# A change to a kernel

A Trainium2 kernel in raw Bass. Each change is traced through the code before it is run; then its result is given, and at the end why.

## The inputs

From the reference program:

~~~python
D_MODEL = 1024
BATCH = 1
SEQ = 1024
DEPTH = 4
DEC_BATCH = 8
DEC_SEQ = 1
PAST_LEN = 2048
PAGE_SIZE = 128
N_MIXERS = 3
N_A_LAYERS = (DEPTH + 2) // 3
N_B_LAYERS = (DEPTH + 1) // 3
N_C_LAYERS = DEPTH // 3
A_HEADS = 8
A_NOPE = 64
A_ROPE = 32
A_QK = A_NOPE + A_ROPE
A_V = 64
A_Q_LORA = 384
A_KV_LORA = 256
A_WIDTH = A_HEADS * A_V
A_IN = A_Q_LORA + A_KV_LORA + A_ROPE + A_WIDTH
ROPE_THETA = 10000.0
Q_BLOCK = 128
B_EXPAND = 128
B_HEADS = D_MODEL // B_EXPAND
B_DK = B_EXPAND
B_WIDTH = D_MODEL
B_DV = B_WIDTH // B_HEADS
B_CHUNK = 64
C_WIDTH = D_MODEL
C_HEADS = 8
C_BW = C_WIDTH // C_HEADS
C_CONV = 4
C_GATE_C = 8.0
EPS = 1e-6
kernel_name = 'mla_hgrn2_rglru_hybrid_step'
~~~

The reference program's inputs, by name, type and shape:

~~~text
x_prompt: float32 [1, 1024, 1024]
x_sample: float32 [8, 1, 1024]
cache_ckv: float32 [2, 160, 128, 256]
cache_kpe: float32 [2, 160, 128, 32]
page_table: int32 [8, 16]
state_hgrn: float32 [1, 8, 8, 128, 128]
state_conv: float32 [1, 8, 3, 1024]
state_lru: float32 [1, 8, 1024]
norm_g: float32 [4, 1024]
mla_w_in: float32 [2, 1024, 1184]
mla_g_q_lora: float32 [2, 384]
mla_g_kv: float32 [2, 256]
mla_w_uq: float32 [2, 384, 768]
mla_w_ukv: float32 [2, 256, 1024]
mla_g_q: float32 [2, 96]
mla_g_k: float32 [2, 96]
mla_w_out: float32 [2, 512, 1024]
hgrn_w_in: float32 [1, 1024, 4096]
hgrn_lower_bounds: float32 [4, 1024]
hgrn_g_norm: float32 [1, 128]
hgrn_w_out: float32 [1, 1024, 1024]
rglru_w_in: float32 [1, 1024, 2048]
rglru_conv_w: float32 [1, 4, 1024]
rglru_conv_b: float32 [1, 1024]
rglru_w_a: float32 [1, 8, 128, 128]
rglru_b_a: float32 [1, 1024]
rglru_w_x: float32 [1, 8, 128, 128]
rglru_b_x: float32 [1, 1024]
rglru_L: float32 [1, 1024]
rglru_w_out: float32 [1, 1024, 1024]
~~~

## The kernel

This version passes the check below. Parts that the changes do not touch are left out, as marked.

~~~python
from contextlib import ExitStack
import concourse.bass as bass
import numpy as np
from concourse import mybir
F32 = mybir.dt.float32
I32 = mybir.dt.int32
ACT = mybir.ActivationFunctionType
ALU = mybir.AluOpType
AX = mybir.AxisListType
P = 128
D = 1024
KD = D // P
# ... lines 13 to 15 left out
NT = 3
TT = T // NT
# ... lines 18 to 20 left out
NOPE, ROPE, DV = 64, 32, 64
QK = NOPE + ROPE
QL, KVL = 384, 256
NQL, NKV = QL // P, KVL // P
# ... lines 25 to 31 left out
def wait(engine, sem, count):
    if not (isinstance(count, int) and count <= 0):
        engine.wait_ge(sem, count)
def tiles(n=NT):
    return [(t, slice(t * TT, (t + 1) * TT)) for t in range(n)]
# ... lines 37 to 39 left out
class Chip:
    def __init__(self, nc, ctx, dram):
        self.nc, self.dram = nc, dram
# ... lines 43 to 50 left out
        self.ps = ctx.enter_context(nc.psum_tensor("ps", [P, 8, 512], F32))
# ... lines 52 to 55 left out
def load_ln_exp(nc):
    nc.scalar.add_instruction(mybir.InstLoadActFuncSet(name=nc.get_next_instruction_name(),
                                                       engine=mybir.EngineType.Activation,
# ... lines 59 to 81 left out
    def sem(self, name):
        self.sems.append(self.nc.alloc_semaphore(name + self.tag))
        return self.sems[-1]
    def block(self):
        return self.ctx.enter_context(self.nc.Block())
class Norm:
# ... lines 88 to 99 left out
    def square(self, act, m, u):
        if not isinstance(m, int) or m >= 2:
# ... lines 102 to 112 left out
    def sum(self, pe):
        nc, c = self.c.nc, self.c
        for buf, sem, count in ((self.acc, self.accumulated, KD - 2), (self.sq[:, (KD - 1) % 2, :], self.squared, KD)):
            pe.wait_ge(sem, count)
            for t, cols in tiles():
                mm = nc.tensor.matmul(c.ps[:, t, 0:TT], c.ones[:, :], buf[:, cols],
                                      start=(buf is self.acc), stop=(buf is not self.acc))
        mm.then_inc(self.summed, 1)
    def root(self, act):
# ... lines 122 to 126 left out
        nc.scalar.activation(split_tiles(self.rstd[:, :]), c.ps[:, 0:NT, 0:TT], ACT.Ln,
# ... lines 128 to 142 left out
    nc, dram = c.nc, c.dram
# ... lines 144 to 179 left out
def streamed_projection(c, w, blocks, kt, src, drain, norm_layer=None):
    nc = c.nc
    with Stage(c) as st:
# ... lines 183 to 202 left out
        def _(pe):
            def one(m, u, landed, first=False):
                pe.wait_ge(w_landed[u], landed)
                if not first:
                    pe.wait_ge(drained, m - 1)
                for t, cols in tiles():
                    for k in range(kt):
                        mm = nc.tensor.matmul(c.ps[:, NT * u + t, 0:TT], ws[:, u, k, :], src[:, k, cols],
                                              start=(k == 0), stop=(k == kt - 1))
                mm.then_inc(summed, 1)
            for u in range(2):
                one(u, u, 16, first=True)
# ... lines 215 to 223 left out
        def _(dve):
            def one(m, u):
                dve.wait_ge(summed, m + 1)
                drain(m, c.ps[:, NT * u:NT * u + NT, 0:TT]).then_inc(drained, 1)
# ... lines 228 to 251 left out
def split_tiles(ap):
    return ap.rearrange("p (a t) -> p a t", a=NT)
def block_of(buf, m):
    return buf[:, bass.ds(m, 1), :].rearrange("p b (a t) -> p (b a) t", a=NT)
# ... lines 256 to 258 left out
class Mla:
    def __init__(self, st):
        self.z = st.sb("latents", [P, NQL + NKV + NG, T])
        self.cq = self.z[:, 0:NQL, :]
        self.ckv = self.z[:, NQL:NQL + NKV, :]
        self.gate = self.z[:, NQL + NKV:, :]
        self.trig = st.sb("trig", [P, T])
        self.kraw = st.sb("kraw", [P, T])
# ... lines 267 to 271 left out
def latent_norm(nc, c, engine, which, buf, n, width, gain, sq, rstd, s):
    if which == "scalar":
        for k in range(n):
            if k >= 2:
                engine.wait_ge(s["summed"], k - 1)
            nc.scalar.activation(sq[:, k % 2, :], buf[:, k, :], ACT.Square).then_inc(s["squared"], 1)
        engine.wait_ge(s["summed"], n)
        nc.scalar.activation(split_tiles(rstd[:, :]), c.ps[:, NT:2 * NT, 0:TT], ACT.Ln,
                             scale=1.0 / width, bias=c.eps()).then_inc(s["logged"], 1)
        engine.wait_ge(s["logged"], 1)
        nc.scalar.activation(rstd[:, :], rstd[:, :], ACT.Exp, scale=-0.5).then_inc(s["rstd"], 1)
    elif which == "tensor":
        for k in range(n):
            engine.wait_ge(s["squared"], k + 1)
            for t, cols in tiles():
                mm = nc.tensor.matmul(c.ps[:, NT + t, 0:TT], c.ones[:, :], sq[:, k % 2, cols],
                                      start=(k == 0), stop=(k == n - 1))
            mm.then_inc(s["summed"], 1)
    else:
        engine.wait_ge(s["rstd"], 1)
# ... lines 292 to 294 left out
def mla_latents(c, m, j):
    nc, dram = c.nc, c.dram
    with Stage(c) as st:
# ... lines 298 to 303 left out
        loads = st.sem("loads")
# ... lines 305 to 313 left out
        @block.sync
        def _(sp):
            sp.dma_start(wkpe[:, :, :], dram["w_kpe"][j]).then_inc(loads, 16)
            sp.dma_start(m.trig[:, :], dram["trig"]).then_inc(loads, 16)
            sp.dma_start(gql[:, :], dram["g_q_lora"][j]).then_inc(loads, 16)
            sp.dma_start(gkv[:, :], dram["g_kv"][j]).then_inc(loads, 16)
            sp.dma_start(m.wuv[:, :, :], dram["w_uv"][j]).then_inc(loads, 16)
            sp.wait_ge(sem_kv["done"], NKV)
            sp.dma_start(dram["o_ckv"][j], m.ckv).then_inc(stored, 16)
            sp.wait_ge(kpe_done, 1)
            sp.dma_start(dram["o_kpe"][j], m.kraw[NOPE:QK, :]).then_inc(stored, 16)
            sp.wait_ge(stored, 32)
        @block.tensor
        def _(pe):
            latent_norm(nc, c, pe, "tensor", m.ckv, NKV, KVL, gkv, sq, rstd[:, 0, :], sem_kv)
            pe.wait_ge(loads, 16 * 5)
            for t, cols in tiles():
                for k in range(KD):
                    mm = nc.tensor.matmul(c.ps[NOPE:P, t, 0:TT], wkpe[:, k, :], c.h[:, k, cols],
                                          start=(k == 0), stop=(k == KD - 1))
            mm.then_inc(kpe_summed, 1)
            pe.wait_ge(sem_kv["logged"], 1)
            latent_norm(nc, c, pe, "tensor", m.cq, NQL, QL, gql, sq, rstd[:, 1, :], sem_q)
            pe.wait_ge(sem_kv["done"], NKV)
            for tt in range(QT + 1):
                rows = P if tt < QT else NS
                if tt >= 2:
                    pe.wait_ge(v_drained, tt - 1)
                for k in range(NKV):
                    mm = nc.tensor.matmul(c.ps[0:rows, 6 + tt % 2, :], m.ckv[:, k, tt * P:tt * P + rows],
                                          m.wuv[:, k, :], start=(k == 0), stop=(k == NKV - 1))
                mm.then_inc(v_summed, 1)
        @block.scalar
        def _(act):
            load_ln_exp(nc)
            latent_norm(nc, c, act, "scalar", m.ckv, NKV, KVL, gkv, sq, rstd[:, 0, :], sem_kv)
            latent_norm(nc, c, act, "scalar", m.cq, NQL, QL, gql, sq, rstd[:, 1, :], sem_q)
            for tt in range(QT + 1):
                rows = P if tt < QT else NS
                act.wait_ge(v_summed, tt + 1)
                nc.scalar.activation(m.v[0:rows, tt, :], c.ps[0:rows, 6 + tt % 2, :], ACT.Copy) \
                  .then_inc(v_drained, 1)
            for k in range(NG):
                nc.scalar.activation(m.gate[:, k, :], m.gate[:, k, :], ACT.Silu)
        @block.vector
        def _(dve):
            dve.wait_ge(loads, 16 * 5)
            latent_norm(nc, c, dve, "vector", m.ckv, NKV, KVL, gkv, sq, rstd[:, 0, :], sem_kv)
            dve.wait_ge(kpe_summed, 1)
            nc.vector.tensor_tensor(split_tiles(rot[NOPE:QK, 0, :]), c.ps[NOPE:QK, 0:NT, 0:TT],
                                    split_tiles(m.trig[NOPE:QK, :]), ALU.mult).then_inc(kpe_parts, 1)
            nc.vector.tensor_tensor(split_tiles(rot[NOPE:QK, 1, :]), c.ps[QK:P, 0:NT, 0:TT],
                                    split_tiles(m.trig[QK:P, :]), ALU.mult).then_inc(kpe_parts, 1)
            dve.wait_ge(kpe_parts, 2)
            nc.vector.tensor_tensor(m.kraw[NOPE:QK, :], rot[NOPE:QK, 0, :], rot[NOPE:QK, 1, :],
                                    ALU.add).then_inc(kpe_done, 1)
            latent_norm(nc, c, dve, "vector", m.cq, NQL, QL, gql, sq, rstd[:, 1, :], sem_q)
def mla_prompt_attention(c, m, j, o_tok):
    nc, dram = c.nc, c.dram
    with Stage(c) as st:
        wq = st.sb("w_q", [P, 2, NQL, P])
        wk = st.sb("w_k", [P, 2, NKV, NOPE])
        q = st.sb("q", [P, 2, T])
        kn = st.sb("kn", [P, 2, T])
        qraw = st.sb("qraw", [P, T])
        rot = st.sb("rotated", [P, T])
        sq_q = st.sb("sq_q", [P, T])
        sq_k = st.sb("sq_k", [P, T])
        rk = st.sb("rk", [P, T])
        probs = st.sb("probs", [P, 2, SEQ])
        probs_t = st.sb("probs_t", [P, 4, 512])
        causal = st.sb("causal", [P, P])
        gq = st.sb("g_q", [QK, 2])
        gqk = st.sb("g_qk", [QK, 1])
        rq = st.sb("rq", [P, 2, 2 * QT])
        nmax = st.sb("nmax", [P, 2])
        bias = st.sb("bias", [P, 2])
        rowsum = st.sb("rowsum", [P, 4])
        inv = st.sb("inv", [P, 2])
        prod = st.sb("prod", [QK, NS])
# ... lines 394 to 404 stand in the diff
        sq_k_done = st.sem("sq_k_done")
        q_done = st.sem("q_done")
        rk_logged = st.sem("rk_logged")
        rk_done = st.sem("rk_done")
        kn_done = st.sem("kn_done")
        rq_logged = st.sem("rq_logged")
        rq_done = st.sem("rq_done")
        qs_done = st.sem("qs_done")
        prod_done = st.sem("prod_done")
        scored = st.sem("scored")
        masked = st.sem("masked")
        maxed = st.sem("maxed")
        snew_done = st.sem("snew_done")
        bias_done = st.sem("bias_done")
        exped = st.sem("exped")
        turned = st.sem("turned")
        pt_ready = st.sem("pt_ready")
        pv_read = st.sem("pv_read")
        inverted = st.sem("inverted")
        o_stored = st.sem("o_stored")
        block = st.block()
        NX = 11
        batches = [(qt, b) for qt in range(QT) for b in range(qt // 4 + 1)]
        NB = len(batches)
        of_tile = [[(n, b) for n, (q_, b) in enumerate(batches) if q_ == qt] for qt in range(QT)]
        def heads(engine, attend):
            attend(0, 0, 1)
            with engine.Fori(0, (H - 2) // 2) as i:
                attend(2 * i + 1, 1, 2 * i + 2)
                attend(2 * i + 2, 0, 2 * i + 3)
            attend(H - 1, 1, None)
        def ahead(part, h, u, following, qt):
            if qt < QT:
                part(h, u, qt)
            elif following is not None:
                part(following, 1 - u, qt - QT)
        def place(steps, n):
            if n in steps:
                steps[n]()
        def take_tiles(engine, copy, h):
            def step(n, t, cols):
                def f():
                    engine.wait_ge(x_summed, NX * h + (n + 1))
                    if n == 0:
                        wait(engine, kn_done, h)
                        wait(engine, sq_k_done, h)
                    if n == NT:
# ... lines 452 to 472 stand in the diff
                    load(2 * i + u, u)
# ... lines 474 to 480 stand in the diff
                nc.gpsimd.tensor_tensor(qraw[NOPE:QK, :], qraw[NOPE:QK, :], m.trig[NOPE:QK, :], ALU.mult) \
                  .then_inc(q_parts, 1)
                pool.wait_ge(q_parts, 2 * h + 2)
                nc.gpsimd.tensor_tensor(qraw[NOPE:QK, :], qraw[NOPE:QK, :], rot[NOPE:QK, :], ALU.add) \
                  .then_inc(qraw_done, 1)
                pool.wait_ge(qraw_done, h + 1)
                wait(pool, scored, QT * h - QT)
                nc.gpsimd.tensor_tensor(q[0:QK, u, :], qraw[0:QK, :], gqk[:, 0:1].broadcast_to([QK, T]),
                                        ALU.mult).then_inc(q_done, 1)
            pool.wait_ge(gains_done, 1)
            scale_q(0, 0)
            scale_q(1, 1)
            with pool.Fori(1, H // 2) as i:
                for u in range(2):
                    scale_q(2 * i + u, u)
# ... lines 496 to 506 stand in the diff
                def k_tile(t, cols):
                    def f():
# ... lines 509 to 518 stand in the diff
                def k_sums(t, cols):
# ... lines 520 to 526 stand in the diff
                                         start=True, stop=True).then_inc(x_summed, 1)
                    return f
                def q_sums():
                    pe.wait_ge(rk_logged, NT * h + NT)
                    pe.wait_ge(sq_q_done, h + 1)
                    for qt in range(QT):
                        nc.tensor.matmul(X[:, qt:qt + 1], sq_q[0:QK, qt * P:(qt + 1) * P], c.ones[0:QK, 0:1],
                                         start=True, stop=True)
                    nc.tensor.matmul(X[:, QT:QT + NS], c.ones[0:QK, :], sq_q[0:QK, SEQ:T],
                                     start=True, stop=True).then_inc(x_summed, 1)
                def new_scores():
                    pe.wait_ge(prod_done, h + 1)
                    nc.tensor.matmul(X[:, 0:NS], c.ones[0:QK, :], prod[:, :],
                                     start=True, stop=True).then_inc(x_summed, 1)
                qs = [q_tile(*x) for x in tiles()]
                ks = [k_tile(*x) for x in tiles()]
                rs = [k_sums(*x) for x in tiles()]
                return {0: ks[0], 1: ks[1], 2: ks[2], 3: qs[0], 4: qs[1], 5: qs[2],
                        6: rs[0], 7: rs[1], 8: rs[2], 10: q_sums, 13: new_scores}
            def scores(h, u, qt):
                if qt == 0:
                    pe.wait_ge(q_done, h + 1)
                    pe.wait_ge(kn_done, h + 1)
                wait(pe, exped, QT * h + (qt - 1))
                n = (qt + 1) * P
                for lo in range(0, n, 512):
                    hi = min(n, lo + 512)
                    mm = nc.tensor.matmul(S[qt % 2][:, lo:hi], q[0:QK, u, qt * P:(qt + 1) * P],
                                          kn[0:QK, u, lo:hi], start=True, stop=True)
                mm.then_inc(scored, 1)
            def turn(h, qt):
                pe.wait_ge(exped, QT * h + (qt + 1))
                for n, b in of_tile[qt]:
                    wait(pe, pt_ready, NB * h + (n - 1))
                    for kt in range(4 * b, min(4 * b + 4, qt + 1)):
                        mm = nc.tensor.transpose(c.ps[:, 4 + n % 2, (kt % 4) * P:(kt % 4 + 1) * P],
                                                 probs[:, qt % 2, kt * P:(kt + 1) * P], c.ident[:, :])
                    mm.then_inc(turned, 1)
            def weigh(h, qt):
                wait(pe, o_stored, QT * h + qt)
                for n, b in of_tile[qt]:
                    pe.wait_ge(pt_ready, NB * h + (n + 1))
                    for kt in range(4 * b, min(4 * b + 4, qt + 1)):
                        mm = nc.tensor.matmul(c.ps[:, 6, 0:DV],
                                              probs_t[:, n % 4, (kt % 4) * P:(kt % 4 + 1) * P],
                                              m.v[:, kt, bass.ds(h * DV, DV)],
                                              start=(kt == 0), stop=(kt == qt))
                    mm.then_inc(pv_read, 1)
            def attend(h, u, following):
                steps = {} if following is None else prep(following, 1 - u)
                for qt in range(QT):
                    ahead(scores, h, u, following, qt + 2)
                    place(steps, 2 * qt)
# ... lines 580 to 586 stand in the diff
            scores(0, 0, 1)
            turn(0, 0)
            heads(pe, attend)
        @block.vector
        def _(dve):
            def prep(h, u):
                def keys():
                    dve.wait_ge(rk_done, h + 1)
                    wait(dve, scored, QT * h - QT)
                    nc.vector.tensor_tensor(kn[0:QK, u, :], m.kraw[0:QK, :], rk[0:QK, :], ALU.mult) \
                      .then_inc(kn_done, 1)
                def sample_queries():
                    dve.wait_ge(rq_done, h + 1)
                    dve.wait_ge(q_done, h + 1)
                    wait(dve, x_summed, NX * h)
                    nc.vector.tensor_tensor(qs_now[:, :], q[0:QK, u, SEQ:T], rq[0:QK, u, QT:QT + NS],
                                            ALU.mult).then_inc(qs_done, 1)
                    dve.wait_ge(qs_done, 2 * h + 1)
                    dve.wait_ge(kn_done, h + 1)
                    nc.vector.tensor_tensor(prod[:, :], qs_now[:, :], kn[0:QK, u, SEQ:T],
                                            ALU.mult).then_inc(prod_done, 1)
                    nc.vector.tensor_copy(m.qs[:, bass.ds(h, 1), :].rearrange("p a n -> p (a n)"), qs_now[:, :]) \
                      .then_inc(qs_done, 1)
                def new_scores():
                    dve.wait_ge(x_summed, NX * h + NX)
                    dve.wait_ge(qs_done, 2 * h + 2)
                    nc.vector.tensor_copy(m.snew[:, :, bass.ds(h, 1)].rearrange("p n a -> p (n a)"),
                                          X[:, 0:NS]).then_inc(snew_done, 1)
                takes = take_tiles(dve, nc.vector.tensor_copy, h)
                return {0: takes[0], 2: takes[2], 4: takes[4], 10: keys, 12: sample_queries, 14: new_scores}
            def row_max(h, u, qt):
                b = qt % 2
                diag = S[b][:, qt * P:(qt + 1) * P]
                if qt == 0:
                    dve.wait_ge(rq_done, h + 1)
                dve.wait_ge(scored, QT * h + (qt + 1))
                nc.vector.tensor_tensor(diag, diag, causal[:, :], ALU.add).then_inc(masked, 1)
                dve.wait_ge(masked, QT * h + (qt + 1))
                nc.vector.tensor_reduce(nmax[:, b:b + 1], S[b][:, 0:(qt + 1) * P], AX.X, ALU.max,
                                        negate=True).then_inc(maxed, 1)
                dve.wait_ge(maxed, QT * h + (qt + 1))
                wait(dve, exped, QT * h + (qt - 1))
                nc.vector.tensor_tensor(bias[:, b:b + 1], nmax[:, b:b + 1], rq[:, u, qt:qt + 1],
                                        ALU.mult).then_inc(bias_done, 1)
            def take_turned(h, qt):
                for n, b in of_tile[qt]:
                    width = (min(4 * b + 4, qt + 1) - 4 * b) * P
                    dve.wait_ge(turned, NB * h + (n + 1))
                    wait(dve, pv_read, NB * h + (n - 3))
                    nc.vector.tensor_copy(probs_t[:, n % 4, 0:width], c.ps[:, 4 + n % 2, 0:width]) \
                      .then_inc(pt_ready, 1)
            def attend(h, u, following):
                steps = {} if following is None else prep(following, 1 - u)
                for qt in range(QT):
                    ahead(row_max, h, u, following, qt + 2)
                    place(steps, 2 * qt)
                    ahead(lambda h, u, qt: take_turned(h, qt), h, u, following, qt + 1)
                    place(steps, 2 * qt + 1)
                    dve.wait_ge(exped, QT * h + (qt + 1))
                    nc.vector.reciprocal(inv[:, qt % 2:qt % 2 + 1], rowsum[:, qt % 4:qt % 4 + 1]) \
                      .then_inc(inverted, 1)
                    dve.wait_ge(inverted, QT * h + (qt + 1))
                    dve.wait_ge(pv_read, NB * h + (of_tile[qt][-1][0] + 1))
                    nc.vector.tensor_scalar(o_tok[:, qt, bass.ds(h * DV, DV)], c.ps[:, 6, 0:DV],
                                            inv[:, qt % 2:qt % 2 + 1], None, op0=ALU.mult) \
                      .then_inc(o_stored, 1)
            dve.wait_ge(loads, 32)
            nc.vector.tensor_tensor(gqk[:, :], gq[:, 0:1], gq[:, 1:2], ALU.mult).then_inc(gains_done, 1)
            for f in prep(0, 0).values():
                f()
            row_max(0, 0, 0)
            row_max(0, 0, 1)
            take_turned(0, 0)
            heads(dve, attend)
        @block.scalar
        def _(act):
            load_ln_exp(nc)
            def prep(h, u):
                def q_squares():
                    act.wait_ge(qraw_done, h + 1)
# ... lines 667 to 673 stand in the diff
                        act.wait_ge(x_summed, NX * h + (2 * NT + t + 1))
                        if t == 0:
                            wait(act, kn_done, h)
                        nc.scalar.activation(rk[0:QK, cols], X[0:QK, 0:TT], ACT.Ln, scale=1.0 / QK,
                                             bias=c.eps(QK)).then_inc(rk_logged, 1)
                    return f
                def k_exp():
                    act.wait_ge(rk_logged, NT * h + NT)
                    nc.scalar.activation(rk[0:QK, :], rk[0:QK, :], ACT.Exp, scale=-0.5).then_inc(rk_done, 1)
                def q_log():
                    act.wait_ge(x_summed, NX * h + (NX - 1))
                    wait(act, exped, QT * h - QT)
                    wait(act, qs_done, 2 * h - 2)
                    nc.scalar.activation(rq[:, u, :], X[:, 0:2 * QT], ACT.Ln, scale=1.0 / QK,
                                         bias=c.eps()).then_inc(rq_logged, 1)
                def q_exp():
                    act.wait_ge(rq_logged, h + 1)
                    nc.scalar.activation(rq[:, u, :], rq[:, u, :], ACT.Exp, scale=-0.5,
                                         bias=c.const[:, C_LNSCALE:C_LNSCALE + 1]).then_inc(rq_done, 1)
                takes = take_tiles(act, lambda out, x: nc.scalar.activation(out, x, ACT.Copy), h)
                rs = [k_log(*x) for x in tiles()]
                return {1: [takes[1]], 3: [takes[3]], 4: [k_squares], 5: [takes[5]], 6: [rs[0]], 7: [rs[1]],
                        8: [rs[2], k_exp], 9: [q_squares], 10: [q_log], 11: [q_exp]}
            def exponentials(h, u, qt):
                act.wait_ge(bias_done, QT * h + (qt + 1))
                if qt >= 2:
                    act.wait_ge(turned, NB * h + (of_tile[qt - 2][-1][0] + 1))
                else:
                    wait(act, turned, NB * h + (of_tile[QT - 2 + qt][-1][0] + 1 - NB))
                wait(act, inverted, QT * h + (qt - 3))
                n = (qt + 1) * P
                nc.scalar.activation(probs[:, qt % 2, 0:n], S[qt % 2][:, 0:n], ACT.Exp,
                                     scale=rq[:, u, qt:qt + 1], bias=bias[:, qt % 2:qt % 2 + 1],
                                     accum_out=rowsum[:, qt % 4:qt % 4 + 1]).then_inc(exped, 1)
            def attend(h, u, following):
                steps = {} if following is None else prep(following, 1 - u)
                for qt in range(QT):
                    ahead(exponentials, h, u, following, qt + 2)
                    for n in (2 * qt, 2 * qt + 1):
                        for f in steps.get(n, []):
                            f()
            for fs in prep(0, 0).values():
                for f in fs:
                    f()
            exponentials(0, 0, 0)
            exponentials(0, 0, 1)
            heads(act, attend)
def mla_sample_attention(c, m, j):
    nc, dram = c.nc, c.dram
    with Stage(c) as st:
        nat = st.sb("pages", [P, 2, PAGES, NAT])
        RING = 4
        lat_t = st.sb("latents_t", [P, RING, NKV, PAGE])
        kpe_t = st.sb("kpe_t", [ROPE, RING, PAGE])
        wukt = st.sb("w_uk_t", [NOPE, H, KVL])
        wuk = st.sb("w_uk_all", [P, NKV, H * NOPE])
        table = st.sb("page_table", [1, NS * PAGES], I32)
        qlat = st.sb("latent_queries", [P, NKV, NS, H])
        qpe = st.sb("rope_queries", [ROPE, NS, H])
        sq = st.sb("key_squares", [P, 2, H * NOPE])
        kk = st.sb("kpe_squares", [P, 2, PAGES, ROPE])
        kks = st.sb("kpe_sums", [P, 2, PAGES])
        ss = st.sb("sums", [P, 2, PAGES, H])
        rk = st.sb("rk", [P, PAGES, H])
        sc = st.sb("scores", [P, PAGES, H])
        pr = st.sb("probs", [P, PAGES, H])
        mx = st.sb("max", [P, H])
        top = st.sb("top", [H, 1])
        diag = st.sb("diag", [H, H])
        mall = st.sb("max_all", [P, H])
        pnew = st.sb("new_prob", [P, H])
        lsum = st.sb("row_sums", [P, H])
        ltot = st.sb("total", [P, H])
        part = st.sb("new_part", [P, NKV, H])
        ckvs = st.sb("new_latents", [P, NS, NKV])
        loads = st.sem("loads")
        wk_landed = st.sem("wk_landed")
        nat_landed = [st.sem("nat_landed0"), st.sem("nat_landed1")]
        ring_landed = [st.sem(f"ring_landed{r}") for r in range(RING)]
        q_summed = st.sem("q_summed")
# ... lines 754 to 786 left out
        def sequences(engine, pages, tail):
# ... lines 788 to 790 left out
            with engine.Fori(1, (NS - 2) // 2) as i:
# ... lines 792 to 800 left out
        def _(sp):
            sp.dma_start(table[:, :], dram["page_table"]).then_inc(loads, 16)
            sp.dma_start(wukt[:, :, :], dram["w_uk_t"][j]).then_inc(wk_landed, 16)
            sp.dma_start(wuk[:, :, :], dram["w_uk_all"][j]).then_inc(wk_landed, 16)
            sp.wait_ge(loads, 16)
# ... lines 806 to 824 left out
        def _(pool):
            def kpe_squares(b, u):
                pool.wait_ge(nat_landed[u], 16 * PAGES * ((b - u) // 2 + 1) if isinstance(b, int)
# ... lines 828 to 837 left out
        def _(pe):
# ... lines 839 to 858 left out
            def pages(b, u, steps):
                for p in range(PAGES):
# ... lines 861 to 869 left out
                    cols = slice(p * H, (p + 1) * H)
                    for k in range(NKV):
                        nc.tensor.matmul(SC[u][:, cols], lat_t[:, r, k, :],
                                         qlat[:, k, bass.ds(b, 1), :].rearrange("p a h -> p (a h)"),
                                         start=(k == 0), stop=False)
                    nc.tensor.matmul(SC[u][:, cols], kpe_t[:, r, :],
# ... lines 876 to 879 left out
            for h in range(H):
                for k in range(NKV):
                    mm = nc.tensor.matmul(c.ps[:, 4 + k, h * NS:(h + 1) * NS], wukt[:, h, k * P:(k + 1) * P],
                                          m.qs[0:NOPE, h, :], start=True, stop=True)
# ... lines 884 to 914 left out
        def _(dve):
            def tail(b, u):
                def finish_scores():
# ... lines 918 to 923 left out
                    nc.vector.tensor_reduce(mx[:, :], sc[:, :, :].rearrange("p a h -> p h a"), AX.X, ALU.max) \
# ... lines 925 to 929 left out
                def top_score():
                    dve.wait_ge(mx_turned, b + 1)
                    nc.vector.tensor_reduce(top[:, :], SMALL[0:H, 0:P], AX.X, ALU.max).then_inc(top_done, 1)
# ... lines 933 to 944 left out
                def page_sums():
                    dve.wait_ge(pr_done, 2 * b + 2)
                    nc.vector.tensor_reduce(lsum[:, :], pr[:, :, :].rearrange("p a h -> p h a"), AX.X, ALU.add) \
# ... lines 948 to 969 left out
            def pages(b, u, steps):
                for p in range(PAGES):
# ... lines 972 to 974 left out
                    nc.vector.tensor_reduce(ss[:, u, p, :], sq[:, p % 2, :].rearrange("p (h d) -> p h d", h=H),
                                            AX.X, ALU.add).then_inc(ssum, 1)
                    run(steps, p)
                dve.wait_ge(kk_done, b + 1)
                nc.vector.tensor_reduce(kks[:, u, :], kk[:, u, :, :], AX.X, ALU.add).then_inc(kks_done, 1)
# ... lines 980 to 985 left out
            for k in range(NKV):
# ... lines 987 to 989 left out
                nc.vector.tensor_copy(ckvs[:, :, k], m.ckv[:, k, SEQ:T])
            nc.vector.tensor_copy(qpe[:, :, :].rearrange("p n h -> p h n"), m.qs[NOPE:QK, :, :]) \
# ... lines 992 to 1041 left out
def heads_in_pairs(engine, head):
    head(0, 0, 1)
    with engine.Fori(0, (H - 2) // 2) as i:
# ... lines 1045 to 1047 left out
def hgrn_lower_bound(c, layer, lb, olb):
    nc, dram = c.nc, c.dram
    with Stage(c) as st:
# ... lines 1051 to 1054 left out
        loads = st.sem("loads")
# ... lines 1056 to 1059 left out
        def _(sp):
            sp.dma_start(raw[:, :, :], dram["hgrn_bounds"]).then_inc(loads, 16)
        @block.vector
        def _(dve):
# ... lines 1064 to 1069 left out
            dve.wait_ge(loads, 16)
            step(nc.vector.tensor_reduce(top[:, :], raw[:, :, :].rearrange("p l k -> p k l"), AX.X, ALU.max))
# ... lines 1072 to 1074 left out
            step(nc.vector.tensor_reduce(tot[:, :], raw[:, :, :].rearrange("p l k -> p k l"), AX.X, ALU.add))
            step(nc.vector.reciprocal(inv[:, :], tot[:, :]))
            step(nc.vector.tensor_reduce(tot[:, :], raw[:, 1:layer + 1, :].rearrange("p l k -> p k l"),
                                         AX.X, ALU.add))
# ... lines 1079 to 1085 left out
def hgrn_heads(c, out, lb, olb):
    nc, dram = c.nc, c.dram
    NU = 12
    QSCALE = P ** -0.5
    with Stage(c) as st:
# ... lines 1091 to 1112 left out
        loads = st.sem("loads")
# ... lines 1114 to 1157 left out
        def _(sp):
            sp.dma_start(att[:, :, :], dram["hgrn_masks"]).then_inc(loads, 16)
            sp.dma_start(sel[:, :, :], dram["sel"]).then_inc(loads, 16)
            sp.dma_start(gn[:, :], dram["hgrn_g_norm"]).then_inc(loads, 16)
            def weights(h, first=False):
                for n in range(4):
                    if not first:
# ... lines 1165 to 1167 left out
            def head(h, following):
# ... lines 1169 to 1171 left out
                if not isinstance(h, int):
# ... lines 1173 to 1183 left out
            weights(0, first=True)
# ... lines 1185 to 1191 left out
        def _(pe):
            def unit(h, n):
                kind, t = divmod(n, 3)
                bank = c.ps[:, 4 + n % 2, :]
# ... lines 1196 to 1198 left out
                if KINDS[kind] != "i":
                    for kk in range(KD):
                        mm = nc.tensor.matmul(bank[:, 0:TT], ws[:, kind, kk, :], c.h[:, kk, t * TT:(t + 1) * TT],
                                              start=(kk == 0), stop=(kk == KD - 1))
                else:
                    for e in range(3):
                        tt = 3 * t + e
                        rows = P if tt < QT else NS
                        for kk in range(KD):
                            mm = nc.tensor.matmul(bank[0:rows, e * P:(e + 1) * P],
# ... lines 1209 to 1211 left out
            def head(h, u, following):
# ... lines 1213 to 1224 left out
                for a in range(CHUNKS):
                    cols = slice(a * P, (a + 1) * P)
                    mm = nc.tensor.matmul(pair(0)[:, a, :], k[:, cols], q[:, cols], start=True, stop=True)
                mm.then_inc(att_summed, 1)
                wait(pe, rs_logged, NT * h)
# ... lines 1230 to 1278 left out
                for t, cols in tiles():
                    if t == 2:
                        pe.wait_ge(rs_logged, NT * h + 1)
                    nc.tensor.matmul(c.ps[:, 6 + t % 2, 0:TT], c.ones[:, :], gl[:, cols],
                                     start=True, stop=True).then_inc(ss_summed, 1)
            pe.wait_ge(loads, 48)
# ... lines 1285 to 1288 left out
        def _(act):
            def drain_unit(h, u, n):
                kind, t = divmod(n, 3)
                bank = c.ps[:, 4 + n % 2, :]
                act.wait_ge(unit_summed, NU * h + (n + 1))
                if KINDS[kind] != "i":
                    place = {"f": 0, "q": 1, "g": 2}[KINDS[kind]]
                    nc.scalar.activation(raw[:, place, t * TT:(t + 1) * TT], bank[:, 0:TT], ACT.Copy) \
                      .then_inc(unit_drained, 1)
                    return
                if t == 2:
                    nc.scalar.activation(v[0:NS, u, QT, :], bank[0:NS, 2 * P:3 * P], ACT.Copy)
                full = 3 if t < 2 else 2
                nc.scalar.activation(v[:, u, 3 * t:3 * t + full, :],
                                     bank[:, 0:full * P].rearrange("p (a n) -> p a n", a=full), ACT.Copy) \
# ... lines 1304 to 1310 left out
            def forget_key_query(h):
                act.wait_ge(unit_drained, NU * h + 2 * NT)
# ... lines 1313 to 1326 left out
            def head(h, u, following):
# ... lines 1328 to 1363 left out
                for t, cols in tiles():
                    act.wait_ge(ss_summed, NT * h + (t + 1))
                    nc.scalar.activation(rs[:, cols], c.ps[:, 6 + t % 2, 0:TT], ACT.Ln, scale=1.0 / P,
                                         bias=c.eps()).then_inc(rs_logged, 1)
                act.wait_ge(rs_logged, NT * h + NT)
# ... lines 1369 to 1401 left out
        def _(dve):
# ... lines 1403 to 1409 left out
            def head(h, u, following):
                dve.wait_ge(ln_done, h + 1)
                for a in range(CHUNKS):
                    cols = slice(a * P, (a + 1) * P)
                    nc.vector.tensor_tensor_scan(b[:, cols], c.ones[:, :], gl[:, cols], 0.0,
# ... lines 1415 to 1488 left out
            dve.wait_ge(loads, 48)
# ... lines 1490 to 1503 left out
def rglru_decay_rate(c, m8, p8):
    nc, dram = c.nc, c.dram
    with Stage(c) as st:
# ... lines 1507 to 1512 left out
        loads = st.sem("loads")
# ... lines 1514 to 1517 left out
        def _(sp):
            sp.dma_start(lam[:, :], dram["rg_lam"]).then_inc(loads, 16)
# ... lines 1520 to 1525 left out
        def _(dve):
# ... lines 1527 to 1532 left out
            dve.wait_ge(loads, 16)
# ... lines 1534 to 1549 left out
def rglru_heads(c, out, m8, p8):
    nc, dram = c.nc, c.dram
    NU = 6
    PRE = CONV - 1
    with Stage(c) as st:
# ... lines 1555 to 1573 left out
        loads = st.sem("loads")
# ... lines 1575 to 1596 left out
        R, I = c.ps[:, 2:2 + NT, 0:TT], c.ps[:, 5:5 + NT, 0:TT]
        @block.sync
        def _(sp):
            sp.dma_start(convw[:, :, :], dram["rg_small"]).then_inc(loads, 16)
            sp.dma_start(sconv[:, :, :, :], dram["state_conv"]).then_inc(loads, 16)
            sp.dma_start(slru[:, :, :], dram["state_lru"]).then_inc(loads, 16)
            def weights(h, u, first=False):
                for n in range(2):
                    if not first:
# ... lines 1606 to 1611 left out
            weights(0, 0, first=True)
# ... lines 1613 to 1623 left out
        def _(pe):
            def unit(h, n):
# ... lines 1626 to 1629 left out
                for kk in range(KD):
                    mm = nc.tensor.matmul(c.ps[:, n % 2, 0:TT], ws[:, kind, kk, :], c.h[:, kk, t * TT:(t + 1) * TT],
                                          start=(kk == 0), stop=(kk == KD - 1))
                mm.then_inc(unit_summed, 1)
            def head(h, u, following):
# ... lines 1635 to 1639 left out
                for e, done in enumerate((r_done, i_done)):
                    wait(pe, done, h)
                    for t, cols in tiles():
                        mm = nc.tensor.matmul(c.ps[:, 2 + NT * e + t, 0:TT], wg[:, u, e, :], y[:, cols],
# ... lines 1644 to 1652 left out
        def _(act):
            def drain_unit(h, u, n):
# ... lines 1655 to 1660 left out
                dst = (xb if kind == 0 else graw)[:, u, lo + t * TT:lo + (t + 1) * TT]
                nc.scalar.activation(dst, c.ps[:, n % 2, 0:TT], ACT.Copy).then_inc(unit_drained, 1)
            def head(h, u, following):
# ... lines 1664 to 1669 left out
                act.wait_ge(loads, 48)
# ... lines 1671 to 1708 left out
        def _(dve):
# ... lines 1710 to 1751 left out
            dve.wait_ge(loads, 48)
# ... lines 1753 to 1762 left out
    nc, dram = c.nc, c.dram
# ... lines 1764 to 1787 left out
def shape_constants(past):
# ... lines 1789 to 1792 left out
    trig[NOPE:QK] = np.concatenate([np.cos(ang), np.cos(ang)])
# ... lines 1794 to 1798 left out
    return {
# ... lines 1800 to 1803 left out
        "causal": np.where(r[None, :] <= r[:, None], 0.0, -1e30).astype(np.float32),
    }
def layouts(i):
# ... lines 1807 to 1816 left out
    uq = np.concatenate([uq, uq[..., NOPE + half:], uq[..., NOPE:NOPE + half]], axis=3).reshape(nl, QL, H * P)
    ukv = a["mla_w_ukv"].reshape(nl, KVL, H, NOPE + DV)
    uk, uv = ukv[..., :NOPE].reshape(nl, KVL, H * NOPE), ukv[..., NOPE:].reshape(nl, KVL, H * DV)
    out = {
# ... lines 1821 to 1827 left out
        "w_uk": stack(lambda w: weight_blocks(w, NOPE), uk),
        "w_uk_all": stack(lambda w: weight_blocks(w, H * NOPE)[0], uk),
        "w_uk_t": uk.reshape(nl, KVL, H, NOPE).transpose(0, 3, 2, 1),
        "w_uv": stack(lambda w: weight_blocks(w, H * DV)[0], uv),
        "g_qk": np.stack([a["mla_g_q"], a["mla_g_k"]], axis=-1),
# ... lines 1833 to 1856 left out
def kernel(**inputs):
# ... lines 1858 to 1865 left out
    arrays, dram = layouts(inputs), {}
    for name, a in arrays.items():
        dram[name] = nc.dram_tensor("in_" + name, a.shape, mybir.dt.from_np(a.dtype), kind="ExternalInput").ap()
    for name, shape in outs.items():
        dram[name] = nc.dram_tensor(name, shape, F32, kind="ExternalOutput").ap()
# ... lines 1871 to 1873 left out
    ckv = r["o_ckv"].transpose(0, 3, 2, 1).reshape(nl, T, KVL)
    kpe = r["o_kpe"].transpose(0, 2, 1)
    return (x[:SEQ].reshape(1, SEQ, D), x[SEQ:].reshape(NS, 1, D),
            ckv[:, :SEQ].reshape(nl, 1, SEQ, KVL), kpe[:, :SEQ].reshape(nl, 1, SEQ, ROPE),
            ckv[:, SEQ:].reshape(nl, NS, 1, KVL), kpe[:, SEQ:].reshape(nl, NS, 1, ROPE),
# ... lines 1879 to 1882 left out
~~~

## The check

Each version is built for the chip and then run in the instruction-level simulator with its race detector on. The run must end, and the outputs must be finite and agree with the reference within bounds. A version can fail by a data race, a semaphore race, a deadlock, NaN or inf, wrong values, a read of memory that it has not written, or a refusal by the build. The simulator fills memory that was never written with NaN and refuses most reads of bytes that still belong to an earlier tile.

## Change 1, to the kernel above

~~~diff
--- before.py
+++ after.py
@@ -394,11 +394,15 @@
         qs_now = st.sb("qs_now", [QK, NS])
         S = [c.ps[:, 0:2, :].rearrange("p a n -> p (a n)"), c.ps[:, 2:4, :].rearrange("p a n -> p (a n)")]
         X = c.ps[:, 7, :]
+        def wait_taken(engine, h, n):
+            engine.wait_ge(x_taken[n % 2], NT * h + (n // 2 + 1))
+        def bank(h, n):
+            return c.ps[:, n if isinstance(h, int) and h == 0 else 7, :]
         loads = st.sem("loads")
         w_landed = [st.sem("w_landed0"), st.sem("w_landed1")]
         gains_done = st.sem("gains_done")
         x_summed = st.sem("x_summed")
-        x_taken = st.sem("x_taken")
+        x_taken = [st.sem("x_taken_by_vector"), st.sem("x_taken_by_scalar")]
         q_parts = st.sem("q_parts")
         qraw_done = st.sem("qraw_done")
         sq_q_done = st.sem("sq_q_done")
@@ -452,21 +456,21 @@
                         wait(engine, q_done, h)
                         wait(engine, sq_q_done, h)
                     if n < NT:
-                        copy(m.kraw[0:NOPE, cols], X[0:NOPE, 0:TT]).then_inc(x_taken, 1)
+                        copy(m.kraw[0:NOPE, cols], bank(h, n)[0:NOPE, 0:TT]).then_inc(x_taken[n % 2], 1)
                     else:
-                        copy(qraw[:, cols], X[:, 0:TT]).then_inc(x_taken, 1)
+                        copy(qraw[:, cols], bank(h, n)[:, 0:TT]).then_inc(x_taken[n % 2], 1)
                 return f
             return [step(n, *tiles()[n % NT]) for n in range(2 * NT)]
         @block.sync
         def _(sp):
-            sp.dma_start(causal[:, :], dram["causal"]).then_inc(loads, 16)
-            sp.dma_start(gq[:, :], dram["g_qk"][j]).then_inc(loads, 16)
             def load(h, u):
                 for slot, w in ((wq, dram["w_uq"][j]), (wk, dram["w_uk"][j])):
                     sp.dma_start(slot[:, u, :, :], w[bass.ds(h, 1)].rearrange("a p k m -> p (a k) m")) \
                       .then_inc(w_landed[u], 16)
-            for u in range(2):
-                load(u, u)
+            load(0, 0)
+            sp.dma_start(gq[:, :], dram["g_qk"][j]).then_inc(loads, 16)
+            sp.dma_start(causal[:, :], dram["causal"]).then_inc(loads, 16)
+            load(1, 1)
             with sp.Fori(1, H // 2) as i:
                 for u in range(2):
                     sp.wait_ge(x_summed, 2 * NX * i + (NX * u - 2 * NX + 2 * NT))
@@ -474,7 +478,8 @@
         @block.gpsimd
         def _(pool):
             def scale_q(h, u):
-                pool.wait_ge(x_taken, 2 * NT * h + 2 * NT)
+                wait_taken(pool, h, 2 * NT - 2)
+                wait_taken(pool, h, 2 * NT - 1)
                 wait(pool, sq_q_done, h)
                 nc.gpsimd.tensor_tensor(rot[NOPE:QK, :], qraw[QK:P, :], m.trig[QK:P, :], ALU.mult) \
                   .then_inc(q_parts, 1)
@@ -496,11 +501,13 @@
         @block.tensor
         def _(pe):
             def prep(h, u):
+                first = isinstance(h, int) and h == 0
                 def q_tile(t, cols):
                     def f():
-                        pe.wait_ge(x_taken, 2 * NT * h + (NT + t))
+                        if not first:
+                            wait_taken(pe, h, NT + t - 1)
                         for k in range(NQL):
-                            mm = nc.tensor.matmul(X[:, 0:TT], wq[:, u, k, :], m.cq[:, k, cols],
+                            mm = nc.tensor.matmul(bank(h, NT + t)[:, 0:TT], wq[:, u, k, :], m.cq[:, k, cols],
                                                   start=(k == 0), stop=(k == NQL - 1))
                         mm.then_inc(x_summed, 1)
                     return f
@@ -509,10 +516,10 @@
                         if t == 0:
                             wait(pe, snew_done, h)
                             pe.wait_ge(w_landed[u], 16 * h + (32 - 16 * u))
-                        else:
-                            pe.wait_ge(x_taken, 2 * NT * h + t)
+                        elif not first:
+                            wait_taken(pe, h, t - 1)
                         for k in range(NKV):
-                            mm = nc.tensor.matmul(X[0:NOPE, 0:TT], wk[:, u, k, :], m.ckv[:, k, cols],
+                            mm = nc.tensor.matmul(bank(h, t)[0:NOPE, 0:TT], wk[:, u, k, :], m.ckv[:, k, cols],
                                                   start=(k == 0), stop=(k == NKV - 1))
                         mm.then_inc(x_summed, 1)
                     return f
@@ -520,7 +527,7 @@
                     def f():
                         if t == 0:
                             pe.wait_ge(sq_k_done, h + 1)
-                            pe.wait_ge(x_taken, 2 * NT * h + 2 * NT)
+                            wait_taken(pe, h, 2 * NT - 1)
                         else:
                             pe.wait_ge(rk_logged, NT * h + t)
                         nc.tensor.matmul(X[0:QK, 0:TT], c.ones[0:QK, 0:QK], sq_k[0:QK, cols],
@@ -580,7 +587,6 @@
                     ahead(lambda h, u, qt: turn(h, qt), h, u, following, qt + 1)
                     place(steps, 2 * qt + 1)
                     weigh(h, qt)
-            pe.wait_ge(loads, 32)
             for f in prep(0, 0).values():
                 f()
             scores(0, 0, 0)
@@ -667,7 +673,8 @@
                     wait(act, x_summed, NX * h)
                     nc.scalar.activation(sq_q[0:QK, :], qraw[0:QK, :], ACT.Square).then_inc(sq_q_done, 1)
                 def k_squares():
-                    act.wait_ge(x_taken, 2 * NT * h + NT)
+                    wait_taken(act, h, NT - 2)
+                    wait_taken(act, h, NT - 1)
                     nc.scalar.activation(sq_k[0:QK, :], m.kraw[0:QK, :], ACT.Square).then_inc(sq_k_done, 1)
                 def k_log(t, cols):
                     def f():
~~~

### Trace

**Step 1. The hunks in order.**
- Helpers: `wait_taken` and `bank` are added, and `x_taken` becomes two semaphores.
- `take_tiles`: the source becomes `bank(h, n)`, the increment goes to `x_taken[n % 2]`.
- `sync`: head 0 weights go first, then `gq`, `causal`, then head 1 weights.
- `scale_q`: one wait becomes two.
- `q_tile`, `k_tile`: head 0 drops the taken waits and writes banks 0 to 5; other heads keep bank 7 with new waits.
- `k_sums`: waits on `wait_taken(pe, h, 5)`.
- Tensor queue: `pe.wait_ge(loads, 32)` is removed.
- `k_squares`: two waits.

**Step 2. Who increments each half of `x_taken`?** Vector places `takes[0]`, `takes[2]`, `takes[4]`; Scalar places `takes[1]`, `takes[3]`, `takes[5]`. Even n thus comes only from Vector, odd n only from Scalar, three increments per head on each. `wait_taken` asks for `NT * h + (n // 2 + 1)`:
- head 0: n=0,2,4 ask even 1,2,3; n=1,3,5 ask odd 1,2,3.
- head 4: n=0 asks 13, n=5 asks 15.
- head 7: n=5 asks 24 = 3·8, the final total.

Each count names exactly the intended take, with one incrementing engine per semaphore. With h a loop expression, `NT * h + const` has the form that other waits already use.

**Step 3. Which heads get separate banks?** `bank` tests `isinstance(h, int) and h == 0`. Head 0 is prepared once, by `prep(0, 0)` on each of the three queues; `take_tiles` receives the same h. `attend(0, 0, 1)` prepares h=1, an int but not 0, so bank 7. The loop passes `2 * i + 1` and `2 * i + 2`, which are not Python ints; all get bank 7. Writer and reader agree on the bank. `c.ps[:, n, :]` is 2-D, and TT = 1032/3 = 344 fp32 fits in 512. The destinations start at partition 0 and are PSUM fp32, read by Vector or Scalar, which is legal. No GpSimd operand is in PSUM.

**Step 4. Head 0 on the tensor queue.** `k_tile(0)` waits `w_landed[0]` ≥ 32; then six groups go to banks 0..5 with no further wait. Can any overwrite an unread tile? Each has its own bank, `start=(k == 0)` opens each group, and `x_summed` rises 1..6. The take of n waits for n+1. The Trainium skill's tensor engine page states that MATMULs start and complete in program order, so count n+1 means bank n is complete. Tensor may be writing bank n+1 while n is read: different banks, so no collision.

**Step 5. Do scores overwrite banks 0 to 3 too early?** `scores(0, 0, 0)` writes banks 0-1 and `scores(0, 0, 1)` banks 2-3. The first waits `q_done` ≥ 1. GpSimd increments that after `wait_taken(pool, 0, 4)` (even ≥ 3) and `wait_taken(pool, 0, 5)` (odd ≥ 3), so all six takes have finished. Transposes into banks 4 and 5 come later, behind `exped`. The question of reuse is answered by the `q_done` wait.

**Step 6. `k_sums` into bank 7 at head 0.** No take uses bank 7 there. `sq_k_done` ≥ 1 protects the `sq_k` read. Between k-sums, `rk_logged` 1 and 2 gate bank 7; `q_sums` waits 3. `k_squares` reads `kraw` rows 0 to 95: odd ≥ 1 covers tile 1, even ≥ 2 covers tiles 0 and 2. Rows 64 to 95 come from the earlier stage.

**Step 7. Bank 7 for head 1.** `k_tile(0)` waits `snew_done` ≥ 1. `k_tile(1)` waits even ≥ 4 (take 0), `k_tile(2)` odd ≥ 4 (take 1), `q_tile(0)` even ≥ 5 (take 2), `q_tile(1)` odd ≥ 5 (take 3), `q_tile(2)` even ≥ 6 (take 4), `k_sums(0)` odd ≥ 6 (take 5). Every reuse of bank 7 is behind its reader, and the last wait inherits the earlier ones.

**Step 8. Takes that carry no reuse wait.** Only n=0 waits `kn_done` and `sq_k_done`. Does Scalar's n=1 overwrite `kraw` while the previous head reads it? For head 1 it waits `x_summed` ≥ 13, incremented by `k_tile(1)` after even ≥ 4, which Vector sets after its n=0 waits. Likewise n=4 needs `q_tile(1)`, which waited for take 3, itself behind `q_done` and `sq_q_done`. At head 0 this chain is gone, but the thresholds are 0 and there is no previous head in this stage to protect.

**Step 9. Reordered loads and the removed wait.** The removed `loads` wait covered `causal` and `gq`. Tensor reads neither. Vector reads both after its own `dve.wait_ge(loads, 32)`; GpSimd reads `gqk` after `gains_done`. With two DMAs of 16 each, 32 means both have landed. `w_landed[0]` reaches 32 from two DMAs before Tensor starts; its next load waits `x_summed` ≥ 6, meaning head 0 has read slot 0. Slot 1 is reloaded at 17 = 11 + 6. Reordering changes none of these totals.

**Step 10. Deadlock at head 0?** Vector needs loads, then `x_summed` 1, 3, 5. Scalar does takes 1, 3, then `k_squares` (even ≥ 2, available), then take 5. Tensor's `k_sums(0)` needs both, then `rk_logged` follows. `q_squares` needs `qraw_done`, which GpSimd gives after `gains_done` and six takes. Vector's `keys` needs `rk_done`; no wait points back. `q_sums` then needs `sq_q_done`, already reached.

**Step 11. Earlier stage and cleanup.** Banks 0-5 were used by the latents stage. The end of a stage is left out, so its ordering is not judged; inputs `m.cq` and `m.ckv` depend on the same boundary. Both new semaphores go through `st.sem`, so they join `self.sems` as the others do. One more semaphore is small against the 256 on the core, of which some are reserved.

**Step 12. Weighing.** No fault is found. The riskiest new access is head 0's unthrottled writes to banks 0-5 followed by scores in banks 0-3; `pe.wait_ge(q_done, h + 1)`, backed by both waits in `scale_q`, closes it. The remaining risk is the unseen stage boundary. The forecast is a pass.

Verdict before the run: it passes the check (chance of passing: 93 in 100).

### Result

The version passed the check.

## Why change 1 passed

A near version failed with a semaphore race:

~~~text
SemaphoreRace: Activation (I-2520) waits for semaphore $137 x_taken_4 >= 3, which can be met by DVE (I-1625) (incremented it to 1), Activation (I-2516) (incremented it to 2), DVE (I-1627) (incremented it to 3) and also by DVE (I-1625) (incremented it to 1), Activation (I-2516) (incremented it to 2), Activation (I-2518) (incremented it to 4): on hardware the wait may pass after either.
~~~

From that version to this one:

~~~diff
--- before.py
+++ after.py
@@ -395,4 +395,6 @@
         S = [c.ps[:, 0:2, :].rearrange("p a n -> p (a n)"), c.ps[:, 2:4, :].rearrange("p a n -> p (a n)")]
         X = c.ps[:, 7, :]
+        def wait_taken(engine, h, n):
+            engine.wait_ge(x_taken[n % 2], NT * h + (n // 2 + 1))
         def bank(h, n):
             return c.ps[:, n if isinstance(h, int) and h == 0 else 7, :]
@@ -401,5 +403,5 @@
         gains_done = st.sem("gains_done")
         x_summed = st.sem("x_summed")
-        x_taken = st.sem("x_taken")
+        x_taken = [st.sem("x_taken_by_vector"), st.sem("x_taken_by_scalar")]
         q_parts = st.sem("q_parts")
         qraw_done = st.sem("qraw_done")
@@ -455,7 +457,7 @@
                         wait(engine, sq_q_done, h)
                     if n < NT:
-                        copy(m.kraw[0:NOPE, cols], bank(h, n)[0:NOPE, 0:TT]).then_inc(x_taken, 1)
+                        copy(m.kraw[0:NOPE, cols], bank(h, n)[0:NOPE, 0:TT]).then_inc(x_taken[n % 2], 1)
                     else:
-                        copy(qraw[:, cols], bank(h, n)[:, 0:TT]).then_inc(x_taken, 1)
+                        copy(qraw[:, cols], bank(h, n)[:, 0:TT]).then_inc(x_taken[n % 2], 1)
                 return f
             return [step(n, *tiles()[n % NT]) for n in range(2 * NT)]
@@ -477,5 +479,6 @@
         def _(pool):
             def scale_q(h, u):
-                pool.wait_ge(x_taken, 2 * NT * h + 2 * NT)
+                wait_taken(pool, h, 2 * NT - 2)
+                wait_taken(pool, h, 2 * NT - 1)
                 wait(pool, sq_q_done, h)
                 nc.gpsimd.tensor_tensor(rot[NOPE:QK, :], qraw[QK:P, :], m.trig[QK:P, :], ALU.mult) \
@@ -503,5 +506,5 @@
                     def f():
                         if not first:
-                            pe.wait_ge(x_taken, 2 * NT * h + (NT + t))
+                            wait_taken(pe, h, NT + t - 1)
                         for k in range(NQL):
                             mm = nc.tensor.matmul(bank(h, NT + t)[:, 0:TT], wq[:, u, k, :], m.cq[:, k, cols],
@@ -515,5 +518,5 @@
                             pe.wait_ge(w_landed[u], 16 * h + (32 - 16 * u))
                         elif not first:
-                            pe.wait_ge(x_taken, 2 * NT * h + t)
+                            wait_taken(pe, h, t - 1)
                         for k in range(NKV):
                             mm = nc.tensor.matmul(bank(h, t)[0:NOPE, 0:TT], wk[:, u, k, :], m.ckv[:, k, cols],
@@ -525,5 +528,5 @@
                         if t == 0:
                             pe.wait_ge(sq_k_done, h + 1)
-                            pe.wait_ge(x_taken, 2 * NT * h + 2 * NT)
+                            wait_taken(pe, h, 2 * NT - 1)
                         else:
                             pe.wait_ge(rk_logged, NT * h + t)
@@ -671,5 +674,6 @@
                     nc.scalar.activation(sq_q[0:QK, :], qraw[0:QK, :], ACT.Square).then_inc(sq_q_done, 1)
                 def k_squares():
-                    act.wait_ge(x_taken, 2 * NT * h + NT)
+                    wait_taken(act, h, NT - 2)
+                    wait_taken(act, h, NT - 1)
                     nc.scalar.activation(sq_k[0:QK, :], m.kraw[0:QK, :], ACT.Square).then_inc(sq_k_done, 1)
                 def k_log(t, cols):
~~~

Head 0 now writes six tiles into banks 0 to 5. Its Tensor waits on `x_taken` between tiles are skipped (only the one in `k_sums` stays), so nothing orders Vector's takes (n = 0, 2, 4) against Scalar's first two (n = 1, 3).

In the near version both engines incremented one semaphore and `k_squares` waited for 3. The message gives two ways to reach 3: DVE I-1625, Activation I-2516, DVE I-1627, or DVE I-1625, Activation I-2516 and Activation I-2518. These are likely takes 0, 1, 2, and takes 0, 1, 3. In the second set take 2 may be unfinished, so `ACT.Square` could read `m.kraw` before its third tile is copied. The stale read itself was not run.

The kernel before change 1 also shared the semaphore, but `pe.wait_ge(x_taken, 2 * NT * h + (NT + t))` and its k_tile twin let each tile be produced only after the previous take. That chained the increments in order.

Here `.then_inc(x_taken[n % 2], 1)` gives each semaphore one incrementing engine. `k_squares` waits for Scalar's count 1 and Vector's count 2 at head 0, which are exactly takes 0, 1 and 2. The rule, a count may be reachable by only one set of increments, comes from the message. That ScalarE and VectorE queues are strict FIFO comes from the Trainium skill's PSUM page.

On a chip. No chip run of this version is shown, and a pass in the simulator leaves that open.

The trace in hindsight. The forecast was right. Step 2 decided it: even n comes only from Vector and odd n only from Scalar, so each count names one take. Step 6 applied it to the blamed wait: odd ≥ 1, even ≥ 2. Steps 4 and 7 recount correctly, including 4, 4, 5, 5, 6, 6 for head 1. Step 5 is right about the `q_done` wait but names too many banks: `scores(0, 0, 0)` writes 128 columns, in bank 0 only, and `scores(0, 0, 1)` writes 256, in bank 2 only. Step 3 names the wrong loop values: `2 * i + 1` and `2 * i + 2` are the heads attended, while `prep`, and so `bank`, receives `2 * i + 2` and `2 * i + 3`. Those are not Python ints either, so bank 7 still follows. The trace never says what the shared semaphore would have broken; step 12 ranks the scores in banks 0 to 3 first instead.

Step 10 is false in "`sq_q_done`, already reached": Scalar issues `q_squares` (place 9) after the third log and `k_exp` (place 8), so when Tensor passes `rk_logged` ≥ 3 the count may still be 0. No cycle follows.

Step 11's stage boundary rests on left-out lines; the pass settles it for the simulator only.

To carry over. When a change gives tiles separate banks and drops the waits that made two engines take turns, recheck every semaphore that both engines increment: each waited count must be reachable by only one set of increments, or each engine needs its own semaphore.
